# A change to a kernel

A Trainium2 kernel in Tile. Each change is traced through the code before it is run; then its result is given, and at the end why.

## The inputs

From the reference program:

~~~python
D_MODEL = 2048
BATCH = 1
SEQ = 256
DEPTH = 1
MIX_WIDTH = D_MODEL
HGRN_WIDTH = MIX_WIDTH // 2
HGRN_DK = 128
HGRN_HEADS = HGRN_WIDTH // HGRN_DK
HGRN_DV = HGRN_WIDTH // HGRN_HEADS
HGRN_CHUNK = 64
MLA_WIDTH = MIX_WIDTH - HGRN_WIDTH
MLA_V_DIM = 128
MLA_HEADS = MLA_WIDTH // MLA_V_DIM
MLA_NOPE = 128
MLA_ROPE = 64
MLA_QK = MLA_NOPE + MLA_ROPE
Q_LORA = D_MODEL // 4
KV_LORA = D_MODEL // 8
ATTN_BLOCK = 128
ROPE_BASE = 10000.0
IN_COLS = 4 * HGRN_WIDTH + Q_LORA + KV_LORA + MLA_ROPE
N_GROUPS = 4
EXPERTS_PER_GROUP = 8
N_EXPERTS = N_GROUPS * EXPERTS_PER_GROUP
TOP_K_IN_GROUP = 2
D_EXPERT = D_MODEL // 4
MOE_BLOCK = 256
EPS = 1e-6
kernel_name = "hymba_hgrn2_mla_hmoe_adaln"
~~~

The reference program's inputs, by name, type and shape:

~~~text
x: float32 [1, 256, 2048]
c: float32 [1, 2048]
positions: int32 [1, 256]
w_ada: float32 [1, 2048, 12288]
b_ada: float32 [1, 12288]
norm1_g: float32 [1, 2048]
w_in: float32 [1, 2048, 4928]
hgrn_lb_logits: float32 [2, 1024]
hgrn_onorm_g: float32 [1, 128]
q_a_norm_g: float32 [1, 512]
w_q_up: float32 [1, 512, 1536]
kv_a_norm_g: float32 [1, 256]
w_kv_up: float32 [1, 256, 2048]
q_norm_g: float32 [1, 192]
k_norm_g: float32 [1, 192]
attn_onorm_g: float32 [1, 128]
w_out: float32 [1, 2048, 2048]
norm2_g: float32 [1, 2048]
w_group: float32 [1, 2048, 4]
b_group: float32 [1, 4]
w_router: float32 [1, 2048, 32]
b_router: float32 [1, 32]
w_gate: float32 [1, 32, 2048, 512]
w_up: float32 [1, 32, 2048, 512]
w_down: float32 [1, 32, 512, 2048]
~~~

## The kernel

This version passes the check below. Parts that the changes do not touch are left out, as marked.

~~~python
from contextlib import ExitStack
import numpy as np
import concourse.bass as bass
import concourse.tile as tile
from concourse import mybir
from concourse._compat import with_exitstack
F32 = mybir.dt.float32
F32R = mybir.dt.float32r
I32 = mybir.dt.int32
AF = mybir.ActivationFunctionType
OP = mybir.AluOpType
AX = mybir.AxisListType
PSUM = bass.MemoryType.PSUM
P = 128
D = 2048
RING, NARENA, NTEMP, NSPLIT, RING2 = 5, 14, (8, 6), 4, 2
SPREAD = (1, 4, 7, 5, 5, 3, 1, 1, 1, 1, 1, 1, 0)
EARLY = {33: 1}
AHEAD = 3
T = 256
NE = 32
SL = 32
EPS = 1e-6
MAGIC = 12582912.0
NEG = -3.0e38
C_ID, C_TRI64, C_TRI, C_MASK, C_IOTA, C_IOTM, C_FREQ, C_RESET = (
    0, 128, 256, 384, 640, 672, 704, 736)
C_W = 992
P_C, P_N1, P_N2, P_QA, P_KVA, P_QN, P_KN, P_HO, P_AO, P_LB, P_BA = (
    0, 16, 32, 48, 52, 54, 55, 56, 57, 58, 74)
P_W = 154
R_QPE, R_KPE, R_B = 0, 64, 128
R_W = 164
@with_exitstack
def tile_hybrid_layer(ctx, tc, A, out):
    nc = tc.nc
    V, S, G, PE = nc.vector, nc.scalar, nc.gpsimd, nc.tensor
    cpool = ctx.enter_context(tc.tile_pool(name="consts", bufs=1))
    small = ctx.enter_context(tc.tile_pool(name="small", bufs=5))
    ringA = ctx.enter_context(tc.tile_pool(name="ringA", bufs=RING))
    arena = ctx.enter_context(tc.tile_pool(name="arena", bufs=NARENA))
    psum = ctx.enter_context(tc.tile_pool(name="psum", bufs=1, space=PSUM))
    late = ExitStack()
    ctx.enter_context(late)
    dram = ctx.enter_context(tc.tile_pool(name="dram", bufs=1, space=bass.MemoryType.DRAM))
    tmp_stack = ExitStack()
    split_stack = ExitStack()
    splits = split_stack.enter_context(tc.tile_pool(name="splits", bufs=NSPLIT, side="right"))
    temps = tmp_stack.enter_context(tc.tile_pool(name="temps", bufs=1))
    uid = [0]
    def nm(s):
        uid[0] += 1
        return f"{s}_{uid[0]}"
    def big(shape, name, dt=F32):
        return arena.tile(shape, dt, tag="s", name=nm(name))
    def tmp(shape, name, dt=F32):
        large = int(np.prod(shape[1:])) > 512
        return temps.tile(shape, dt, tag="s" if large else "h", bufs=NTEMP[not large], name=nm(name))
    def sm(n, name="sm"):
        return small.tile([P, n], F32, tag=f"sm{n}", bufs=5 if n < 32 else 3 if n == 64 else 1, name=nm(name))
    def pm(name="pm"):
        return psum.tile([P, 512], F32, tag="m", bufs=3, name=nm(name))
    def pw(name="pw"):
        return psum.tile([P, 512], F32, tag="w", bufs=4, name=nm(name))
    def bc(ap, shape):
        return ap.to_broadcast(shape)
    cst = cpool.tile([P, C_W], F32, name="cst")
    pc = cpool.tile([P, P_W], F32, name="pc")
    pr = cpool.tile([P, R_W], F32, name="pr")
    pos_i = cpool.tile([P, 2], I32, name="pos_i")
    nc.sync.dma_start(pc, A["pcol"])
    nc.sync.dma_start(pos_i, A["pos"])
    ident = cst[:, C_ID:C_ID + 128]
    ones = cpool.tile([P, 128], F32, name="ones")
    G.memset(ones, 1.0)
    tri64 = cst[:, C_TRI64:C_TRI64 + 128]
    reset = cst[:, C_RESET:C_RESET + 256]
    tri = cst[:, C_TRI:C_TRI + 128]
    mask2 = cst[:, C_MASK:C_MASK + 256]
    iota = cst[:, C_IOTA:C_IOTA + 32]
    iotm = cst[:, C_IOTM:C_IOTM + 32]
    pairs = [(2, 3), (4, 5), (6, 7), (8, 9), (0, 1)]
    ad1 = [("ad1", h, c) for h in range(2) for c in range(2)]
    adt = [("adt", kt) for kt in range(4, 16)]
    mods = [("ada", b, ch) for b in ("g1", "m2", "g2") for ch in range(8)] + [("at2", kt) for kt in range(8, 16)]
    last = [[("win", 3, (0, 1))], [("qup", 0), ("kvup", 0), ("win", 3, (2, 3))], [("win", 3, (4, 5))],
            [("qup", 1), ("kvup", 1), ("win", 3, (6, 7))], [("win", 3, (8, 9))]]
    last += [[("wout", 0, j)] for j in range(4)]
    items = ad1[:2]
    def merge(ws, bs):
        done = 0
        for i, w in enumerate(ws):
            items.append(w)
            want = min(len(bs), -(-(i + 1) * len(bs) // len(ws)))
            items.extend(bs[done:want])
            done = want
    merge([("wh", 0, p) for p in pairs], ad1[2:])
    merge([("wh", 1, p) for p in pairs], adt[:4])
    for q in range(1, 3):
        merge([("win", q, p) for p in pairs], adt[4 * q:4 * q + 4])
    late_mods = iter(mods)
    items = [x for i, it in enumerate(items) for x in [it] + [next(late_mods) for _ in range(EARLY.get(i, 0))]]
    for ws, n in zip(last + [[("wout", 1, j)] for j in range(4)], SPREAD):
        items += ws + [next(late_mods) for _ in range(n)]
    assert not list(late_mods)
    experts = [(k, e, q) for e in range(NE) for k, q in (("gu", 0), ("gu", 1), ("gu", 2), ("gu", 3), ("dn", 0), ("dn", 1))]
    items += experts
    index = {it: i for i, it in enumerate(items)}
    def source(it):
        k = it[0]
        if k == "ad1":
            return A["w_ada_1"][it[1], it[2]], 4096
        if k == "adt":
            return A["w_ada_t"][it[1] - 4], 4096
        if k == "wh":
            if it[2] == (0, 1):
                return A["w_in_1h"][it[1]], 1664
            return A["w_in_h"][it[1], it[2][0] // 2 - 1], 2048
        if k == "ada":
            return A["w_ada"][("g1", "m2", "g2").index(it[1]), it[2]], 4096
        if k == "at2":
            return A["w_ada_t2"][it[1] - 8], 4096
        if k == "win":
            if it[2] == (0, 1):
                return A["w_in_1"][it[1] - 1], 3328
            return A["w_in"][it[1] - 1, it[2][0] // 2 - 1], 4096
        if k == "qup":
            return A["w_q_up"][it[1]], 3072
        if k == "kvup":
            return A["w_kv_up"][it[1]], 2048
        if k == "wout":
            return A["w_out"][1 - it[1], it[2]], 4096
        if k == "gu":
            return A["w_gu"][it[1], it[2]], 4096
        return A["w_down"][it[1], it[2]], 4096
    ring = {"next": 0, "cap": [[ringA, RING, 0]], "tile": {}, "limit": len(items)}
    def ring_fill():
        while ring["next"] < ring["limit"]:
            slot = next((c for c in ring["cap"] if c[2] < c[1]), None)
            if slot is None:
                return
            slot[2] += 1
            i = ring["next"]
            src, cols = source(items[i])
            t = slot[0].tile([P, 4096], F32, tag="w", name=nm("wch"))
            nc.sync.dma_start(t[:, :cols], src)
            ring["tile"][i] = (t, slot)
            ring["next"] = i + 1
    def ring_get(it):
        i = index[it]
        assert i in ring["tile"], ("ring order", it, items[ring["next"]])
        return ring["tile"][i][0]
    def ring_done(it):
        t, slot = ring["tile"].pop(index[it])
        slot[2] -= 1
        ring_fill()
    def log_exp_tables(inst):
        load = S.preload_act_table_set("natural_log_exp_and_others")
        tc.add_manual_dep(load.ins, inst.ins.name, mybir.DependencyInfo(mybir.DependencyClass.NoSync, mybir.DependencyReason.DATA),
                          reason="tables")
    def rsqrt(ms, n):
        l = sm(n)
        S.activation(l, ms, AF.Ln)
        y = sm(n)
        S.activation(y, l, AF.Exp, scale=-0.5)
        t = sm(n)
        V.tensor_mul(t, y, y)
        V.tensor_mul(t, t, ms)
        V.tensor_scalar(t, t, -0.5, 1.5, op0=OP.mult, op1=OP.add)
        V.tensor_mul(y, y, t)
        return y
    gate = cpool.tile([P, D], F32, name="gate")
    crow = tmp([1, 1024], "crow"), tmp([1, 1024], "crow")
    for h in range(2):
        nc.scalar.dma_start(crow[h], A["crow"][:, 1024 * h:1024 * h + 1024])
    xx = [tmp([P, 4, 256], "x") for _ in range(4)]
    for j in range(4):
        nc.sync.dma_start(xx[j], A["xT"][:, 4 * j:4 * j + 4])
    ring["limit"] = 3
    ring_fill()
    brow = big([P, 512], "brow")
    nc.scalar.dma_start(brow[0:128:32], A["b_g"])
    nc.sync.dma_start(cst, A["cst"])
    ring["limit"] = len(items)
    ring_fill()
    S.dma_start(pr, A["prow"])
    ca = cpool.tile([P, 16], F32, name="ca")
    cin = pc[:, P_C:P_C + 16]
    S.activation(ca, cin, AF.Sigmoid)
    V.tensor_mul(ca, ca, cin)
    one_row = cpool.tile([1, P], F32, name="one_row")
    V.memset(one_row, 1.0)
    for h in range(4):
        ps = pm("pc")
        PE.matmul(ps, one_row, crow[h // 2][:, 512 * (h % 2):512 * (h % 2) + 512], start=True, stop=True)
        g = gate[:, 512 * h:512 * h + 512]
        i = S.activation(g, ps, AF.Sigmoid)
        if h == 3:
            log_exp_tables(i)
        V.tensor_mul(g, g, ps)
    acc = {}
    rows = cpool.tile([P, 512], F32, name="rows")
    sh1 = cpool.tile([P, 16], F32, name="sh1")
    a1 = cpool.tile([P, 16], F32, name="a1")
    sh2 = cpool.tile([P, 16], F32, name="sh2")
    a2 = cpool.tile([P, 16], F32, name="a2")
    g1 = cpool.tile([P, 16], F32, name="g1")
    def ad1_chunk(h, c):
        w = ring_get(("ad1", h, c))
        if c == 0:
            acc["1"] = psum.tile([P, 512], F32, tag="a", bufs=1, name=nm("pad1"))
            V.memset(acc["1"], 0.0)
        for i in range(8):
            j, kt = i % 4, 8 * c + i
            PE.matmul(acc["1"][32 * j:32 * j + 1, :], ca[:, kt:kt + 1], w[:, 512 * i:512 * i + 512],
                      start=kt < 4, stop=kt >= 12)
        ring_done(("ad1", h, c))
        if c == 0:
            return
        S.activation(rows, acc["1"], AF.Copy)
        ps = pm("pcol1")
        for n in range(4):
            PE.matmul(ps[:, n:n + 1], rows[:, 128 * n:128 * n + 128], ones[:, 0:1], start=True, stop=True)
        mod_shift(sh1[:, 2 * h:2 * h + 2], ps[:, 0:2], P_BA + 2 * h, 2)
        mod_scale(a1[:, 2 * h:2 * h + 2], ps[:, 2:4], P_BA + 16 + 2 * h, P_N1 + 2 * h, 2)
    def adt_chunk(it, sh, a, b, gain):
        w = ring_get(it)
        i = it[1]
        r = sm(2, "adt")
        for k in range(2):
            wk = w[:, 2048 * k:2048 * k + 2048]
            with tc.high_priority(-120):
                V.scalar_tensor_tensor(wk, wk, 1.0, gate, op0=OP.mult, op1=OP.mult, accum_out=r[:, k:k + 1])
        ring_done(it)
        mod_shift(sh[:, i:i + 1], r[:, 0:1], b + i, 1)
        mod_scale(a[:, i:i + 1], r[:, 1:2], b + 16 + i, gain + i, 1)
    def mod_shift(dst, src, b, n):
        V.tensor_add(dst, src, pc[:, b:b + n])
    def mod_scale(dst, src, b, gain, n):
        V.tensor_add(dst, src, pc[:, b:b + n])
        V.scalar_tensor_tensor(dst, dst, 1.0, pc[:, gain:gain + n], op0=OP.add, op1=OP.mult)
    def ada_chunk(b, ch):
        w = ring_get(("ada", b, ch))
        if ch == 0:
            acc[b] = psum.tile([P, 512], F32, tag="a", bufs=1, name=nm("pada"))
            V.memset(acc[b], 0.0)
        for k in range(2):
            kt = 2 * ch + k
            for j in range(4):
                o = D * k + 512 * j
                PE.matmul(acc[b][32 * j:32 * j + 1, :], ca[:, kt:kt + 1], w[:, o:o + 512], start=kt == 0, stop=kt == 15)
        ring_done(("ada", b, ch))
        if ch == 7:
            ada_end(b)
    def ada_end(b):
        if b == "g2":
            for j in range(4):
                V.tensor_add(brow[32 * j:32 * j + 1], brow[32 * j:32 * j + 1], acc[b][32 * j:32 * j + 1])
            return
        S.activation(rows, acc[b], AF.Copy)
        pt = pm("pcol")
        for i in range(4):
            PE.transpose(pt[:, 128 * i:128 * i + 128], rows[:, 128 * i:128 * i + 128], ident)
        t = sm(16)
        V.tensor_copy(t.rearrange("p (j s) -> p s j", j=4), pt.rearrange("p (s q) -> p s q", s=4)[:, :, 0:128:32])
        if b == "g1":
            mod_shift(g1, t, P_BA + 64, 16)
        else:
            mod_shift(sh2[:, 0:8], t[:, 0:8], P_BA + 32, 8)
            mod_scale(a2[:, 0:8], t[:, 8:16], P_BA + 48, P_N2, 8)
    def norm1():
        sq = [big([P, 1024], "sq") for _ in range(4)]
        flat = [x.rearrange("p a b -> p (a b)") for x in xx]
        for j in range(4):
            if j < 2:
                S.activation(sq[j], flat[j], AF.Square)
            else:
                V.tensor_mul(sq[j], flat[j], flat[j])
        V.tensor_add(sq[0], sq[0], sq[1])
        V.tensor_add(sq[2], sq[2], sq[3])
        V.tensor_add(sq[0], sq[0], sq[2])
        V.tensor_add(sq[1][:, :512], sq[0][:, :512], sq[0][:, 512:])
        ps = pm("pss")
        for i in range(2):
            PE.matmul(ps[:, :256], ones, sq[1][:, 256 * i:256 * i + 256], start=i == 0, stop=i == 1)
        ms, y, t = sq[2][:, 0:256], sq[2][:, 256:512], sq[2][:, 512:768]
        V.tensor_scalar(ms, ps[:, :256], 1.0 / D, EPS, op0=OP.mult, op1=OP.add)
        S.activation(t, ms, AF.Ln)
        S.activation(y, t, AF.Exp, scale=-0.5)
        V.tensor_mul(t, y, y)
        V.tensor_mul(t, t, ms)
        V.tensor_scalar(t, t, -0.5, 1.5, op0=OP.mult, op1=OP.add)
        V.tensor_mul(y, y, t)
        for j in range(4):
            for r in range(2):
                v = xx[j][:, 2 * r:2 * r + 2]
                V.tensor_mul(v, v, bc(y[:, None, :], [P, 2, 256]))
    posf = sm(2)
    rope = cpool.tile([P, 2, 2, 32], F32, name="rope")
    cos, sin = rope[:, 0], rope[:, 1]
    def rotary():
        V.tensor_copy(posf, pos_i)
        ang, kk = tmp([P, 64], "ang"), tmp([P, 64], "kk")
        for t in range(2):
            V.tensor_scalar(ang[:, 32 * t:32 * t + 32], cst[:, C_FREQ:C_FREQ + 32], posf[:, t:t + 1], None, op0=OP.mult)
        TWO_PI = 2.0 * np.pi
        c1 = 6.28125
        c2 = float(np.float32(np.round((TWO_PI - c1) * 2.0 ** 22) / 2.0 ** 22))
        c3 = float(np.float32(TWO_PI - c1 - c2))
        for w in range(2):
            V.tensor_scalar(kk, ang, 1.0 / TWO_PI, 0.25 if w == 0 else 0.0, op0=OP.mult, op1=OP.add)
            V.tensor_scalar(kk, kk, MAGIC, MAGIC, op0=OP.add, op1=OP.subtract)
            r = tmp([P, 64], "rr")
            V.scalar_tensor_tensor(r, kk, -c1, ang, op0=OP.mult, op1=OP.add)
            V.scalar_tensor_tensor(r, kk, -c2, r, op0=OP.mult, op1=OP.add)
            V.scalar_tensor_tensor(r, kk, -c3, r, op0=OP.mult, op1=OP.add)
            if w == 0:
                V.tensor_scalar(r, r, float(np.pi / 2), 3.14159250, op0=OP.add, op1=OP.min)
            else:
                V.tensor_scalar(r, r, 3.14159250, None, op0=OP.min)
            V.tensor_scalar(r, r, -3.14159250, None, op0=OP.max)
            last = S.activation(rope[:, w], r.rearrange("p (t i) -> p t i", t=2), AF.Sin)
        log_exp_tables(last)
    act = {}
    def make_h(p):
        q, r = divmod(p, 2)
        if r == 0:
            act[q] = (big([P, 4, 256], "hhi", F32R), big([P, 4, 256], "hlo", F32R))
        hi, lo = act[q]
        sl = slice(2 * r, 2 * r + 2)
        for i in range(2):
            kt = 2 * p + i
            h = xx[q][:, 2 * r + i]
            S.activation(h, h, AF.Identity, scale=a1[:, kt:kt + 1], bias=sh1[:, kt:kt + 1])
        S.activation(hi[:, sl], xx[q][:, sl], AF.Copy)
        V.tensor_sub(lo[:, sl], xx[q][:, sl], hi[:, sl])
    lbc = cpool.tile([P, 16], F32, name="lbc")
    def forget_bound():
        mx8, e0, e1 = sm(8), sm(8), sm(8)
        l0, l1 = pc[:, P_LB:P_LB + 8], pc[:, P_LB + 8:P_LB + 16]
        V.tensor_tensor(mx8, l0, l1, op=OP.max)
        V.tensor_sub(e0, l0, mx8)
        V.tensor_sub(e1, l1, mx8)
        S.activation(e0, e0, AF.Exp)
        S.activation(e1, e1, AF.Exp)
        V.tensor_add(e1, e0, e1)
        V.reciprocal(e1, e1)
        V.tensor_mul(lbc[:, 0:8], e0, e1)
        V.tensor_scalar(lbc[:, 8:16], lbc[:, 0:8], -1.0, 1.0, op0=OP.mult, op1=OP.add)
    proj = {}
    def dense(wt, ncol, kts, lhs, end, turned=False):
        ps = [pw("pacc") for _ in range(2)]
        for i, kt in enumerate(kts):
            w = wt[:, i * ncol:i * ncol + ncol]
            s = splits.tile([P, 2, 512], F32R, tag="s", name=nm("split"))
            S.activation(s[:, 0, :ncol], w, AF.Copy)
            V.tensor_sub(s[:, 1, :ncol], w, s[:, 0, :ncol])
            hi, lo = lhs(kt)
            first, stop = i == 0, kt == kts[-1]
            if turned:
                for h in range(4):
                    c = slice(128 * h, 128 * h + 128)
                    o = ps[h // 2][:, 256 * (h % 2):256 * (h % 2) + 256]
                    PE.matmul(o, s[:, 0, c], hi, start=first and h % 2 == 0, stop=False, skip_group_check=True)
                    PE.matmul(o, s[:, 0, c], lo, start=False, stop=False, skip_group_check=True)
                    PE.matmul(o, s[:, 1, c], hi, start=False, stop=stop, skip_group_check=True)
                continue
            for t in range(2):
# ... lines 369 to 374 left out
    def w_in(it):
        k, q, ns = it
        wt = ring_get(it)
        kts = range(4 * q, 4 * q + 4) if k == "win" else range(2 * q, 2 * q + 2)
        fresh = kts[0] == 0
        off = 0
        for n in ns:
            ncol = 320 if n == 1 else 512
            def lhs(kt):
                hi, lo = act[kt // 4]
                return hi[:, kt % 4], lo[:, kt % 4]
            def end(ps):
                if fresh:
                    proj[n] = big([P, 2, 512], "proj")
                for t in range(2):
                    if fresh:
                        S.activation(proj[n][:, t, :ncol], ps[t][:, :ncol], AF.Copy)
                    else:
                        V.tensor_add(proj[n][:, t, :ncol], proj[n][:, t, :ncol], ps[t][:, :ncol])
# ... lines 394 to 397 left out
    def mix_out(ps, gain, hi, lo, t):
        c = slice(128 * t, 128 * t + 128)
        p4 = ps.rearrange("p (a b) -> p a b", a=4)
        S.activation(hi[:, :, c], p4, AF.Copy, scale=gain)
        V.scalar_tensor_tensor(lo[:, :, c], p4, gain, hi[:, :, c], op0=OP.mult, op1=OP.subtract)
    def head_rstd(o_sb):
        ms = sm(8)
        for t in range(2):
            sq = tmp([P, 512], "sq")
            S.activation(sq, o_sb[:, t], AF.Square)
            V.tensor_reduce(ms[:, 4 * t:4 * t + 4], sq.rearrange("p (a b) -> p a b", a=4), AX.X, OP.add)
        V.tensor_scalar(ms, ms, 1.0 / 128, EPS, op0=OP.mult, op1=OP.add)
        return rsqrt(ms, 8)
# ... lines 411 to 432 left out
        S.activation(kn, d1, AF.Exp, scale=-1.0)
# ... lines 434 to 439 left out
        V.scalar_tensor_tensor(d1, q, qs, d1, op0=OP.mult, op1=OP.mult)
        V.tensor_mul(d3, d3, f)
        V.scalar_tensor_tensor(b, q, qs, b, op0=OP.mult, op1=OP.mult)
# ... lines 443 to 465 left out
        for src, d, u, dst in ((s1, 1, ub, s2), (s2, 2, uc, s3)):
# ... lines 467 to 493 left out
        it = ("wout", half, j)
        def lhs(kt):
            hi, lo = mixT[2 - 2 * half + kt // 4]
            return hi[:, kt % 4], lo[:, kt % 4]
        def end(ps):
            for h in range(4):
                m = xt[j][:, h]
                V.scalar_tensor_tensor(m, ps[h // 2][:, 256 * (h % 2):256 * (h % 2) + 256], g1[:, 4 * j + h:4 * j + h + 1],
                                       m, op0=OP.mult, op1=OP.add)
            if half:
                xt_ready(j)
# ... lines 505 to 507 left out
        dense(ring_get(it), 512, range(8), lhs, end, turned=True)
# ... lines 509 to 511 left out
    def router_load():
        wr2["w"] = big([P, 16, 36], "wr")
        S.dma_start(wr2["w"], A["w_r"])
        v = cpool.tile([P, 36], F32, name="rv")
        V.memset(v, 0.0)
        wr2["v"] = v
        wr2["t"] = []
    def router_begin():
        wr2["ps"] = pm("plog")
    def router_weights(q):
        wr, v = wr2["w"], wr2["v"]
        if q % 2 == 0:
            wr2["t"].append(big([P, 8, 128], "wr2"))
            G.memset(wr2["t"][-1], 0.0)
        k = slice(4 * q, 4 * q + 4)
        V.tensor_mul(wr2["t"][q // 2][:, 4 * (q % 2):4 * (q % 2) + 4, :36], wr[:, k], bc(a2[:, k, None], [P, 4, 36]))
        for kt in range(4 * q, 4 * q + 4):
            V.scalar_tensor_tensor(v, wr[:, kt], sh2[:, kt:kt + 1], v, op0=OP.mult, op1=OP.add)
        if q < 3:
            return
        ps = pm("prb")
        PE.matmul(ps[:, :36], ones, v, start=True, stop=True)
        rb = cpool.tile([P, 36], F32, name="rb")
        V.tensor_add(rb, ps[:, :36], pr[:, R_B:R_B + 36])
        wr2["b"] = rb
# ... lines 537 to 559 left out
        ps = wr2["ps"]
# ... lines 561 to 564 left out
    def x2_rows(j):
        x2[j] = big([P, 2, 512], "x2")
        for t in range(2):
            ps = pw("px2")
            for i in range(4):
                PE.transpose(ps[:, 128 * i:128 * i + 128], xt[j][:, i, 128 * t:128 * t + 128], ident)
            S.activation(x2[j][:, t], ps, AF.Copy)
    def mla_pre():
# ... lines 573 to 584 left out
        M["sskpe"] = cpool.tile([P, 2], F32, name="sskpe")
# ... lines 586 to 607 left out
        kr = cpool.tile([P, 2, 64], F32, name="kr")
# ... lines 609 to 616 left out
    M = {}
    def rot(dst, src, n):
        a, b = src[:, :, :, 0:32], src[:, :, :, 32:64]
        co = bc(cos[:, :, None, :], [P, 2, n, 32])
        si = bc(sin[:, :, None, :], [P, 2, n, 32])
        t1 = tmp([P, 2, n, 32], "rot1")
        t2 = tmp([P, 2, n, 32], "rot2")
# ... lines 624 to 630 left out
    def mla(g):
# ... lines 632 to 641 left out
        def keep(dst, n, o):
            def end(ps):
                for t in range(2):
                    S.activation(dst[:, t], ps[t][:, :n], AF.Copy)
                    if o is None:
                        continue
                    sq = tmp([P, 512], "sq")
                    S.activation(sq[:, :n], ps[t][:, :n], AF.Square)
                    V.tensor_reduce(ss[:, o + 4 * t:o + 4 * t + 4], sq[:, :n].rearrange("p (a b) -> p a b", a=4), AX.X, OP.add)
            return end
# ... lines 652 to 699 left out
        for t, hs in ((0, (0, 1, 2, 3)), (1, (0, 1)), (1, (2, 3))):
# ... lines 701 to 716 left out
            for a, h in enumerate(hs):
                S.activation(s[:, a], s[:, a], AF.Exp, bias=mx[:, a:a + 1],
                             accum_out=den[:, 4 * t + h:4 * t + h + 1])
            ps = pm("ppT")
            sf = s.rearrange("p a b -> p (a b)")
            for i in range(4):
                PE.transpose(ps[:, 128 * i:128 * i + 128], sf[:, 128 * i:128 * i + 128], ident)
            pT = tmp([P, 512], "pT")
            V.tensor_copy(pT, ps)
            if po[t] is None:
                po[t] = pm("pov")
            for a, h in enumerate(hs):
                for k in range(nk):
# ... lines 730 to 738 left out
        V.tensor_mul(o4, o4, bc(r[:, :, None], [P, 8, 128]))
        hi, lo = big([P, 4, 256], "mhi", F32R), big([P, 4, 256], "mlo", F32R)
        mixT[2 + g] = (hi, lo)
        for t in range(2):
            ps = pm("pmt")
            for h in range(4):
                PE.transpose(ps[:, 128 * h:128 * h + 128], o[:, t, 128 * h:128 * h + 128], ident)
            mix_out(ps, pc[:, P_AO:P_AO + 1], hi, lo, t)
    def close_temps():
        nonlocal moe
        tmp_stack.close()
        ringB = late.enter_context(tc.tile_pool(name="ringB", bufs=RING2))
        moe = late.enter_context(tc.tile_pool(name="moe", bufs=2))
        ring["cap"].append([ringB, RING2, 0])
        ring_fill()
    moe = None
    after = {
        ("ad1", 0, 0): norm1,
        ("wh", 0, (6, 7)): rotary,
        ("wh", 0, (0, 1)): forget_bound,
        ("win", 3, (0, 1)): mla_pre,
        ("win", 3, (4, 5)): lambda: (router_load(), hgrn(0)),
        ("win", 3, (8, 9)): lambda: hgrn(1),
        ("ada", "m2", 7): lambda: (router_weights(0), router_weights(1)),
        ("at2", 11): lambda: router_weights(2),
        ("at2", 15): lambda: router_weights(3),
        ("wout", 0, 1): close_temps,
        ("wout", 0, 3): router_begin,
    }
    for it in items[:index[("gu", 0, 0)]]:
        if it[0] == "ad1":
            ad1_chunk(it[1], it[2])
        elif it[0] == "adt":
            adt_chunk(it, sh1, a1, P_BA, P_N1)
        elif it[0] == "at2":
            adt_chunk(it, sh2, a2, P_BA + 32, P_N2)
        elif it[0] == "ada":
            ada_chunk(it[1], it[2])
        elif it[0] in ("win", "wh"):
# ... lines 778 to 782 left out
        if it in after:
            after[it]()
        if it[0] == "adt" and it[1] % 2 == 1:
            make_h(it[1] // 2)
        elif it[0] == "ad1" and it[2] == 1:
            make_h(it[1])
    split_stack.close()
    ringC = late.enter_context(tc.tile_pool(name="ringC", bufs=1, side="right"))
    ring["cap"].append([ringC, 1, 0])
    ring_fill()
    ms = sm(2)
    V.tensor_scalar(ms, wr2["ps"][:, 256:258], 1.0 / D, EPS, op0=OP.mult, op1=OP.add)
# ... lines 795 to 797 left out
        V.scalar_tensor_tensor(lg[:, t], wr2["ps"][:, 128 * t:128 * t + 36], r2[:, t:t + 1], wr2["b"], op0=OP.mult, op1=OP.add)
    for j in range(4):
        x2_rows(j)
    def first_max(vals, n):
        m = sm(2, "mx")
        V.tensor_reduce(m, vals, AX.X, OP.max)
        q = sm(2 * n, "eq").rearrange("p (t e) -> p t e", t=2)
        V.tensor_tensor(q, vals, bc(m[:, :, None], [P, 2, n]), op=OP.is_equal)
        V.tensor_mul(q, q, bc(iotm[:, None, :n], [P, 2, n]))
        f = sm(2, "ft")
        V.tensor_reduce(f, q, AX.X, OP.min)
        V.tensor_tensor(q, bc(iotm[:, None, :n], [P, 2, n]), bc(f[:, :, None], [P, 2, n]), op=OP.is_equal)
        return q, m
# ... lines 811 to 815 left out
    for t in range(2):
        junk = sm(4)
        S.activation(junk, gl[:, t], AF.Exp, bias=ng[:, t:t + 1], accum_out=pg[:, t:t + 1])
    V.reciprocal(pg, pg)
    V.tensor_scalar(goh, goh, -1.0, -NEG, op0=OP.add, op1=OP.mult)
# ... lines 821 to 824 left out
    V.scalar_tensor_tensor(el, oh1, NEG, el, op0=OP.mult, op1=OP.add)
    oh2, m2 = first_max(el, 32)
    dd = sm(2)
    V.tensor_sub(dd, m2, m1)
    S.activation(dd, dd, AF.Exp)
    wa = sm(2)
    V.tensor_scalar_add(wa, dd, 1.0)
    V.reciprocal(wa, wa)
    V.tensor_mul(wa, wa, pg)
    wb = sm(2)
    V.tensor_mul(wb, wa, dd)
    W = cpool.tile([P, 2, 32], F32, name="W")
    sel = cpool.tile([P, 2, 32], F32, name="sel")
    rank = cpool.tile([P, 2, 32], F32, name="rank")
    V.tensor_add(sel, oh1, oh2)
    V.tensor_mul(oh1, oh1, bc(wa[:, :, None], [P, 2, 32]))
    V.tensor_mul(oh2, oh2, bc(wb[:, :, None], [P, 2, 32]))
    V.tensor_add(W, oh1, oh2)
    ps = pm("prank")
    PE.matmul(ps[:, 0:32], tri, sel[:, 0], start=True, stop=True)
    PE.matmul(ps[:, 32:64], ones, sel[:, 0], start=True, stop=False)
    PE.matmul(ps[:, 32:64], tri, sel[:, 1], start=False, stop=True)
    V.scalar_tensor_tensor(rank, ps[:, 0:64].rearrange("p (t e) -> p t e", t=2), 1.0, sel, op0=OP.add, op1=OP.mult)
    V.tensor_scalar(rank, rank, -1.0, None, op0=OP.add)
    rmax = sm(2)
    V.tensor_reduce(rmax[:, 0:1], rank.rearrange("p t e -> p (t e)"), AX.X, OP.max)
    ps = pm("prm")
    PE.transpose(ps[0:1, :128], rmax[:, 0:1], ident)
    V.tensor_reduce(rmax[0:1, 1:2], ps[0:1, :128], AX.X, OP.max)
    V.tensor_scalar(rmax[0:1, 1:2], rmax[0:1, 1:2], 1.0 / SL, 0.5 / SL - 0.5, op0=OP.mult, op1=OP.add)
    V.tensor_scalar(rmax[0:1, 1:2], rmax[0:1, 1:2], MAGIC, MAGIC, op0=OP.add, op1=OP.subtract)
    rounds = cpool.tile([1, 1], I32, name="rounds")
    V.tensor_copy(rounds, rmax[0:1, 1:2])
    XT, PWT = {}, {}
    def gate_rows():
        for j in range(4):
            ps = pw("pg2")
            PE.matmul(ps, ones[32 * j:32 * j + 1, :], brow[32 * j:32 * j + 1], start=True, stop=True, tile_position=(32 * j, 0))
            S.activation(gate[:, 512 * j:512 * j + 512], ps, AF.Copy)
    def dispatch(G4):
        oh = moe.tile([P, 2, 4, SL], F32, tag="oh", bufs=2, name=nm("oh"))
        es = slice(4 * G4, 4 * G4 + 4)
        V.tensor_tensor(oh, bc(rank[:, :, es, None], [P, 2, 4, SL]), bc(iota[:, None, None, :], [P, 2, 4, SL]),
                        op=OP.is_equal)
        ohr = moe.tile([P, 2, 4, SL], F32, tag="ohr", bufs=1, name=nm("ohr"))
        for t in range(2):
            V.tensor_scalar(ohr[:, t], oh[:, t], r2[:, t:t + 1], None, op0=OP.mult)
        V.tensor_mul(oh, oh, bc(W[:, :, es, None], [P, 2, 4, SL]))
        yield
        xt = [big([P, 8, 128], "XT") for _ in range(2)]
        XT[G4] = xt
        for q in range(4):
            ps = pm("pgat")
            for i in range(4):
                kt = 4 * q + i
                for t in range(2):
                    PE.matmul(ps[:, 128 * i:128 * i + 128], x2[kt // 4][:, t, 128 * (kt % 4):128 * (kt % 4) + 128],
                              ohr[:, t], start=t == 0, stop=t == 1)
            for i in range(4):
                kt = 4 * q + i
                dst, src = xt[kt // 8][:, kt % 8], ps[:, 128 * i:128 * i + 128]
                S.activation(dst, src, AF.Identity, bias=sh2[:, kt:kt + 1], scale=a2[:, kt:kt + 1])
            yield
        pt = moe.tile([P, 256], F32, tag="pwt", bufs=2, name=nm("pwt"))
        ps = pm("ppwt")
        for t in range(2):
            PE.transpose(ps[:, 128 * t:128 * t + 128], oh[:, t], ident)
        V.tensor_copy(pt, ps[:, :256])
        PWT[G4] = pt
        yield
    accx = [None] * 4
    def combine(G4, Y4, js=range(4)):
        for j in js:
            if G4 == 0:
                accx[j] = big([P, 2, 512], "accx")
            for t in range(2):
                ps = pw("pcmb")
                PE.matmul(ps, PWT[G4][:, 128 * t:128 * t + 128], Y4[j // 2][:, 512 * (j % 2):512 * (j % 2) + 512],
                          start=True, stop=True)
                V.tensor_add(accx[j][:, t], (x2 if G4 == 0 else accx)[j][:, t], ps)
            if G4 == 7:
                nc.scalar.dma_start(out[:, :, 512 * j:512 * j + 512], accx[j])
    H = {}
    def hidden(gu):
        sg = moe.tile([P, 128], F32, tag="sg", bufs=2, name=nm("sgu"))
        S.activation(sg, gu[:, 0:128], AF.Silu)
        hid = moe.tile([P, 128], F32, tag="hid", bufs=2, name=nm("hid"))
        V.tensor_mul(hid, sg, gu[:, 128:256])
        ps = pm("phT")
        PE.transpose(ps[:, :128], hid, ident)
        H["T"] = moe.tile([P, 128], F32, tag="hT", bufs=2, name=nm("hT"))
        S.activation(H["T"], ps[:, :128], AF.Copy)
    def down(q, w, Y, r):
        py = pw("py")
        for kt in range(4):
            for j in range(4):
                PE.matmul(py[32 * j:32 * j + 32, :256], H["T"][:, 32 * kt:32 * kt + 32],
                          w[:, 1024 * kt + 256 * j:1024 * kt + 256 * j + 256], start=kt == 0, stop=kt == 3)
        for j in range(4):
            c = 1024 * q + 256 * j
            V.tensor_mul(Y[q][r:r + 32, 256 * j:256 * j + 256], py[32 * j:32 * j + 32, :256], gate[32 * j:32 * j + 32, c:c + 256])
# ... lines 926 to 957 left out
    ecnt = cpool.tile([P, 1], F32, name="ecnt")
# ... lines 959 to 961 left out
    with tc.For_i(0, n_rounds, 1):
        V.tensor_scalar(rank, rank, -float(SL), None, op0=OP.add)
        V.memset(ecnt, 0.0)
        with tc.For_i(0, NE, 1) as ei:
# ... lines 966 to 978 left out
            for kt in range(16):
                ps = pm("pgo")
                for t in range(2):
                    PE.matmul(ps[:, :SL], x2[kt // 4][:, t, 128 * (kt % 4):128 * (kt % 4) + 128], ohr[:, t],
                              start=t == 0, stop=t == 1)
                S.activation(XTo[:, kt], ps[:, :SL], AF.Identity, bias=sh2[:, kt:kt + 1], scale=a2[:, kt:kt + 1])
            pt = moe.tile([P, 256], F32, tag="pwt", bufs=2, name=nm("pwto"))
            ps = pm("ppo")
            for t in range(2):
                PE.transpose(ps[:SL, 128 * t:128 * t + 128], oh[:, t], ident)
            V.tensor_copy(pt[:SL], ps[:SL, :256])
            gu = pm("pguo")
            for q in range(4):
                w = ringA.tile([P, 4096], F32, tag="w", name=nm("wo"))
                nc.sync.dma_start(w, A["w_gu"][bass.ds(ei, 1), q].rearrange("e p c -> p (e c)"))
                for i in range(4):
                    kt = 4 * q + i
# ... lines 996 to 999 left out
            for q in range(2):
                w = ringA.tile([P, 4096], F32, tag="w", name=nm("wo"))
                nc.sync.dma_start(w, A["w_down"][bass.ds(ei, 1), q].rearrange("e p c -> p (e c)"))
                down(q, w, Yo, 0)
            for j in range(4):
                for t in range(2):
                    ps = pw("pco")
                    PE.matmul(ps, pt[:SL, 128 * t:128 * t + 128], Yo[j // 2][0:32, 512 * (j % 2):512 * (j % 2) + 512],
                              start=True, stop=True)
                    V.tensor_add(accx[j][:, t], accx[j][:, t], ps)
        for j in range(4):
            nc.scalar.dma_start(out[:, :, 512 * j:512 * j + 512], accx[j])
def _consts():
    c = np.zeros((P, C_W), np.float32)
    i = np.arange(128)
    s, t = i[:, None], i[None, :]
    same = (s // 64) == (t // 64)
    c[:, C_ID:C_ID + 128] = np.eye(128)
    c[:, C_TRI64:C_TRI64 + 128] = same * (s <= t)
    c[:, C_TRI:C_TRI + 128] = s < t
    c[:, C_MASK + 128:C_MASK + 256] = np.where(t <= s, 0.0, NEG)
    c[:, C_IOTA:C_IOTA + 32] = np.arange(32)
    c[:, C_IOTM:C_IOTM + 32] = np.arange(32) - 100.0
    c[:, C_RESET:C_RESET + 256] = np.arange(256) % 64 != 0
    c[:, C_FREQ:C_FREQ + 32] = (np.float32(10000.0) ** (-np.arange(0, 64, 2, dtype=np.float32) / np.float32(64))).astype(np.float32)
    return c
def _layout(i):
    ac = np.ascontiguousarray
    col = lambda v: np.asarray(v).reshape(-1, P).T
    row = lambda v: np.broadcast_to(np.asarray(v).reshape(1, -1), (P, np.asarray(v).size))
    L = {}
    L["cst"] = _consts()
    L["xT"] = ac(np.asarray(i["x"])[0].T.reshape(16, P, T).transpose(1, 0, 2))
    L["pos"] = ac(np.asarray(i["positions"])[0].reshape(2, P).T)
    lbl = np.asarray(i["hgrn_lb_logits"])
    qn, kn = np.asarray(i["q_norm_g"])[0], np.asarray(i["k_norm_g"])[0]
    L["pcol"] = ac(np.concatenate(
        [col(i["c"]), col(i["norm1_g"]), col(i["norm2_g"]), col(i["q_a_norm_g"]), col(i["kv_a_norm_g"]),
         col(qn[:128]), col(kn[:128]), col(i["hgrn_onorm_g"]), col(i["attn_onorm_g"]), col(lbl[0]), col(lbl[1])], axis=1))
    L["prow"] = ac(np.concatenate(
        [row(qn[128:]), row(kn[128:]), row(i["b_group"]), row(i["b_router"])], axis=1))
    wr = np.concatenate([np.asarray(i["w_group"])[0], np.asarray(i["w_router"])[0]], axis=1)
    L["w_r"] = ac(wr.reshape(16, P, 36).transpose(1, 0, 2))
    wa = np.asarray(i["w_ada"])[0].reshape(16, P, 6, 2048)
    ba = np.asarray(i["b_ada"])[0].reshape(6, 2048)
    sh1, sc1, g1, sh2, sc2, g2 = range(6)
    L["pcol"] = ac(np.concatenate([L["pcol"]] + [col(ba[k]) for k in (sh1, sc1, sh2, sc2, g1)], axis=1))
    L["crow"] = np.asarray(i["c"]).reshape(1, D)
    L["b_g"] = ac(ba[g2].reshape(4, 512))
    wt = lambda b: wa[:, :, b].reshape(D, 16, P).transpose(1, 2, 0)
    L["w_ada_t"] = np.stack([wt(sh1), wt(sc1)], axis=2).reshape(16, P, 4096)[4:]
    L["w_ada_t2"] = np.stack([wt(sh2), wt(sc2)], axis=2).reshape(16, P, 4096)[8:]
    t = np.stack([wa[:, :, b, :512].reshape(2, 8, P, 2, 256) for b in (sh1, sc1)], axis=4)
    L["w_ada_1"] = ac(t.transpose(3, 0, 2, 1, 4, 5)).reshape(2, 2, P, 4096)
    blocks = [wa[:, :, g1], np.concatenate([wa[:, :, sh2, :1024], wa[:, :, sc2, :1024]], axis=2), wa[:, :, g2]]
    L["w_ada"] = np.stack([b.reshape(8, 2, P, 2048).transpose(0, 2, 1, 3) for b in blocks]).reshape(3, 8, P, 4096)
    w = np.asarray(i["w_in"])[0].reshape(16, P, 4928).transpose(1, 0, 2)
    cols = [slice(4096, 4608), slice(4608, 4928)]
    for g in range(2):
        for o in (1024, 3072, 2048, 0):
            cols.append(slice(o + 512 * g, o + 512 * g + 512))
    t = np.empty((4, 4, P, 2, 4, 512), np.float32)
    for q in range(4):
        for p in range(4):
            for k in range(2):
                t[q, p, :, k] = w[:, 4 * q:4 * q + 4, cols[2 + 2 * p + k]]
    L["w_in"] = t.reshape(4, 4, P, 4096)[1:]
    L["w_in_h"] = ac(t[0].reshape(4, P, 2, 2, 2, 512).transpose(3, 0, 1, 2, 4, 5)).reshape(2, 4, P, 2048)
    L["w_in_1h"] = np.stack([np.concatenate(
        [w[:, 2 * h:2 * h + 2, cols[k]].reshape(P, -1) for k in range(2)], axis=1) for h in range(2)])
    L["w_in_1"] = np.stack([np.concatenate(
        [w[:, 4 * q:4 * q + 4, cols[k]].reshape(P, -1) for k in range(2)], axis=1) for q in range(1, 4)])
    w = np.asarray(i["w_q_up"])[0].reshape(4, P, 2, 4, 192)
    L["w_q_up"] = np.stack([np.concatenate(
        [w[:, :, g, :, :128].transpose(1, 0, 2, 3).reshape(P, 2048), w[:, :, g, :, 128:].transpose(1, 0, 2, 3).reshape(P, 1024)],
        axis=1) for g in range(2)])
    w = np.asarray(i["w_kv_up"])[0].reshape(2, P, 2, 4, 2, 128)
    L["w_kv_up"] = ac(w.transpose(2, 1, 4, 0, 3, 5)).reshape(2, P, 2048)
    w = np.asarray(i["w_out"])[0].reshape(2, 8, P, 4, 512)
    L["w_out"] = ac(w.transpose(0, 3, 2, 1, 4)).reshape(2, 4, P, 4096)
    t = np.empty((NE, 4, P, 4, 4, 2, 128), np.float32)
    for k, name in enumerate(("w_gate", "w_up")):
        w = np.asarray(i[name])[0].reshape(NE, 4, 4, P, 4, 128)
        t[:, :, :, :, :, k, :] = w.transpose(0, 1, 3, 2, 4, 5)
    L["w_gu"] = t.reshape(NE, 4, P, 4096)
    w = np.asarray(i["w_down"])[0].reshape(NE, 4, P, 2, 1024)
    L["w_down"] = ac(w.transpose(0, 3, 2, 1, 4)).reshape(NE, 2, P, 4096)
    return L
def kernel(**inputs):
# ... lines 1089 to 1092 left out
    for name, a in _layout(inputs).items():
        arrays[f"in_{name}_dram"] = a
        aps[name] = nc.dram_tensor(f"in_{name}_dram", a.shape, mybir.dt.from_np(a.dtype), kind="ExternalInput").ap()
    out = nc.dram_tensor("out_0_dram", (2, P, D), F32, kind="ExternalOutput").ap()
# ... lines 1097 to 1101 left out
~~~

## The check

Each version is built for the chip and then run in the instruction-level simulator with its race detector on. The run must end, and the outputs must be finite and agree with the reference within bounds. A version can fail by a data race, a semaphore race, a deadlock, NaN or inf, wrong values, a read of memory that it has not written, or a refusal by the build. The simulator fills memory that was never written with NaN and refuses most reads of bytes that still belong to an earlier tile. Tile gives a tile its slot at its first write; tiles of one tag take their slots in the order in which the code first writes them, while other ready work may be reordered; a deadlock over slots is found when the kernel is built.

## Change 1, to the kernel above

~~~diff
--- before.py
+++ after.py
@@ -14,7 +14,7 @@
 P = 128
 D = 2048
 RING, NARENA, NTEMP, NSPLIT, RING2 = 5, 14, (8, 6), 4, 2
-SPREAD = (1, 4, 7, 5, 5, 3, 1, 1, 1, 1, 1, 1, 0)
+SPREAD = (1, 4, 7, 6, 6, 3, 1, 1, 1, 1, 0, 0, 0)
 EARLY = {33: 1}
 AHEAD = 3
 T = 256
@@ -23,12 +23,13 @@
 EPS = 1e-6
 MAGIC = 12582912.0
 NEG = -3.0e38
-C_ID, C_TRI64, C_TRI, C_MASK, C_IOTA, C_IOTM, C_FREQ, C_RESET = (
-    0, 128, 256, 384, 640, 672, 704, 736)
-C_W = 992
+C_ID, C_TRI64, C_TRI, C_MASK, C_IOTA, C_IOTM, C_FREQ, C_RESET, C_SEL = (
+    0, 128, 256, 384, 640, 672, 704, 736, 992)
+C_W = 994
 P_C, P_N1, P_N2, P_QA, P_KVA, P_QN, P_KN, P_HO, P_AO, P_LB, P_BA = (
     0, 16, 32, 48, 52, 54, 55, 56, 57, 58, 74)
-P_W = 154
+P_POS = 154
+P_W = 156
 R_QPE, R_KPE, R_B = 0, 64, 128
 R_W = 164
 @with_exitstack
@@ -67,9 +68,7 @@
     cst = cpool.tile([P, C_W], F32, name="cst")
     pc = cpool.tile([P, P_W], F32, name="pc")
     pr = cpool.tile([P, R_W], F32, name="pr")
-    pos_i = cpool.tile([P, 2], I32, name="pos_i")
     nc.sync.dma_start(pc, A["pcol"])
-    nc.sync.dma_start(pos_i, A["pos"])
     ident = cst[:, C_ID:C_ID + 128]
     ones = cpool.tile([P, 128], F32, name="ones")
     G.memset(ones, 1.0)
@@ -82,7 +81,8 @@
     pairs = [(2, 3), (4, 5), (6, 7), (8, 9), (0, 1)]
     ad1 = [("ad1", h, c) for h in range(2) for c in range(2)]
     adt = [("adt", kt) for kt in range(4, 16)]
-    mods = [("ada", b, ch) for b in ("g1", "m2", "g2") for ch in range(8)] + [("at2", kt) for kt in range(8, 16)]
+    mods = [("ada", b, ch) for b, n in (("g1", 8), ("m2", 8), ("m3", 4), ("g2", 8)) for ch in range(n)]
+    mods += [("at2", kt) for kt in range(12, 16)]
     last = [[("win", 3, (0, 1))], [("qup", 0), ("kvup", 0), ("win", 3, (2, 3))], [("win", 3, (4, 5))],
             [("qup", 1), ("kvup", 1), ("win", 3, (6, 7))], [("win", 3, (8, 9))]]
     last += [[("wout", 0, j)] for j in range(4)]
@@ -106,6 +106,13 @@
     experts = [(k, e, q) for e in range(NE) for k, q in (("gu", 0), ("gu", 1), ("gu", 2), ("gu", 3), ("dn", 0), ("dn", 1))]
     items += experts
     index = {it: i for i, it in enumerate(items)}
+    def in_order(inst, before):
+        tc.add_manual_dep(inst.ins, before.ins.name, mybir.DependencyInfo(mybir.DependencyClass.NoSync, mybir.DependencyReason.DATA),
+                          reason="order")
+    def log_exp_tables(inst):
+        load = S.preload_act_table_set("natural_log_exp_and_others")
+        in_order(load, inst)
+        return load
     def source(it):
         k = it[0]
         if k == "ad1":
@@ -117,9 +124,11 @@
                 return A["w_in_1h"][it[1]], 1664
             return A["w_in_h"][it[1], it[2][0] // 2 - 1], 2048
         if k == "ada":
+            if it[1] == "m3":
+                return A["w_ada_3"][it[2]], 4096
             return A["w_ada"][("g1", "m2", "g2").index(it[1]), it[2]], 4096
         if k == "at2":
-            return A["w_ada_t2"][it[1] - 8], 4096
+            return A["w_ada_t2"][it[1] - 12], 4096
         if k == "win":
             if it[2] == (0, 1):
                 return A["w_in_1"][it[1] - 1], 3328
@@ -143,7 +152,9 @@
             i = ring["next"]
             src, cols = source(items[i])
             t = slot[0].tile([P, 4096], F32, tag="w", name=nm("wch"))
-            nc.sync.dma_start(t[:, :cols], src)
+            load = nc.sync.dma_start(t[:, :cols], src)
+            if i == 0:
+                in_order(load, ring["behind"])
             ring["tile"][i] = (t, slot)
             ring["next"] = i + 1
     def ring_get(it):
@@ -154,10 +165,6 @@
         t, slot = ring["tile"].pop(index[it])
         slot[2] -= 1
         ring_fill()
-    def log_exp_tables(inst):
-        load = S.preload_act_table_set("natural_log_exp_and_others")
-        tc.add_manual_dep(load.ins, inst.ins.name, mybir.DependencyInfo(mybir.DependencyClass.NoSync, mybir.DependencyReason.DATA),
-                          reason="tables")
     def rsqrt(ms, n):
         l = sm(n)
         S.activation(l, ms, AF.Ln)
@@ -170,16 +177,14 @@
         V.tensor_mul(y, y, t)
         return y
     gate = cpool.tile([P, D], F32, name="gate")
-    crow = tmp([1, 1024], "crow"), tmp([1, 1024], "crow")
-    for h in range(2):
-        nc.scalar.dma_start(crow[h], A["crow"][:, 1024 * h:1024 * h + 1024])
+    crow = big([P, 2, 512], "crow")
+    nc.scalar.dma_start(crow[0:128:32], A["crow"])
     xx = [tmp([P, 4, 256], "x") for _ in range(4)]
     for j in range(4):
-        nc.sync.dma_start(xx[j], A["xT"][:, 4 * j:4 * j + 4])
-    ring["limit"] = 3
+        x_load = nc.sync.dma_start(xx[j], A["xT"][:, 4 * j:4 * j + 4])
+    ring["behind"] = x_load
+    ring["limit"] = 5
     ring_fill()
-    brow = big([P, 512], "brow")
-    nc.scalar.dma_start(brow[0:128:32], A["b_g"])
     nc.sync.dma_start(cst, A["cst"])
     ring["limit"] = len(items)
     ring_fill()
@@ -188,18 +193,19 @@
     cin = pc[:, P_C:P_C + 16]
     S.activation(ca, cin, AF.Sigmoid)
     V.tensor_mul(ca, ca, cin)
-    one_row = cpool.tile([1, P], F32, name="one_row")
-    V.memset(one_row, 1.0)
     for h in range(4):
         ps = pm("pc")
-        PE.matmul(ps, one_row, crow[h // 2][:, 512 * (h % 2):512 * (h % 2) + 512], start=True, stop=True)
+        PE.matmul(ps, ones[32 * h:32 * h + 1, :], crow[32 * h:32 * h + 1, 0], start=True, stop=True, tile_position=(32 * h, 0))
         g = gate[:, 512 * h:512 * h + 512]
         i = S.activation(g, ps, AF.Sigmoid)
         if h == 3:
-            log_exp_tables(i)
+            tables = log_exp_tables(i)
         V.tensor_mul(g, g, ps)
+    brow = cpool.tile([P, 512], F32, name="brow")
+    G.tensor_copy(brow, crow[:, 1])
     acc = {}
     rows = cpool.tile([P, 512], F32, name="rows")
+    g2row = cpool.tile([P, 512], F32, name="g2row")
     sh1 = cpool.tile([P, 16], F32, name="sh1")
     a1 = cpool.tile([P, 16], F32, name="a1")
     sh2 = cpool.tile([P, 16], F32, name="sh2")
@@ -229,7 +235,7 @@
         r = sm(2, "adt")
         for k in range(2):
             wk = w[:, 2048 * k:2048 * k + 2048]
-            with tc.high_priority(-120):
+            with tc.high_priority(-120 if it[0] == "adt" else -20):
                 V.scalar_tensor_tensor(wk, wk, 1.0, gate, op0=OP.mult, op1=OP.mult, accum_out=r[:, k:k + 1])
         ring_done(it)
         mod_shift(sh[:, i:i + 1], r[:, 0:1], b + i, 1)
@@ -244,6 +250,24 @@
         if ch == 0:
             acc[b] = psum.tile([P, 512], F32, tag="a", bufs=1, name=nm("pada"))
             V.memset(acc[b], 0.0)
+        if b == "m3":
+            for i in range(4):
+                kt = 4 * ch + i
+                for m in range(2):
+                    j, o = 2 * (i % 2) + m, 1024 * i + 512 * m
+                    PE.matmul(acc[b][32 * j:32 * j + 1, :], ca[:, kt:kt + 1], w[:, o:o + 512], start=kt < 2, stop=kt >= 14)
+            ring_done(("ada", b, ch))
+            if ch == 3:
+                S.activation(rows, acc[b], AF.Copy)
+                ps = pm("pcol3")
+                for n in range(4):
+                    PE.matmul(ps[:, 2 * n:2 * n + 2], rows[:, 128 * n:128 * n + 128], cst[:, C_SEL:C_SEL + 2], start=True, stop=True)
+                t = sm(8, "m3")
+                V.tensor_copy(t, ps[:, 0:8])
+                t2 = t.rearrange("p (n b) -> p b n", b=2)
+                mod_shift(sh2[:, 8:12], t2[:, 0], P_BA + 32 + 8, 4)
+                mod_scale(a2[:, 8:12], t2[:, 1], P_BA + 48 + 8, P_N2 + 8, 4)
+            return
         for k in range(2):
             kt = 2 * ch + k
             for j in range(4):
@@ -254,8 +278,7 @@
             ada_end(b)
     def ada_end(b):
         if b == "g2":
-            for j in range(4):
-                V.tensor_add(brow[32 * j:32 * j + 1], brow[32 * j:32 * j + 1], acc[b][32 * j:32 * j + 1])
+            S.activation(g2row, acc[b], AF.Copy)
             return
         S.activation(rows, acc[b], AF.Copy)
         pt = pm("pcol")
@@ -299,7 +322,7 @@
     rope = cpool.tile([P, 2, 2, 32], F32, name="rope")
     cos, sin = rope[:, 0], rope[:, 1]
     def rotary():
-        V.tensor_copy(posf, pos_i)
+        V.tensor_copy(posf, pc[:, P_POS:P_POS + 2].bitcast(I32))
         ang, kk = tmp([P, 64], "ang"), tmp([P, 64], "kk")
         for t in range(2):
             V.tensor_scalar(ang[:, 32 * t:32 * t + 32], cst[:, C_FREQ:C_FREQ + 32], posf[:, t:t + 1], None, op0=OP.mult)
@@ -341,8 +364,8 @@
         V.tensor_tensor(mx8, l0, l1, op=OP.max)
         V.tensor_sub(e0, l0, mx8)
         V.tensor_sub(e1, l1, mx8)
-        S.activation(e0, e0, AF.Exp)
-        S.activation(e1, e1, AF.Exp)
+        in_order(S.activation(e0, e0, AF.Exp), tables)
+        in_order(S.activation(e1, e1, AF.Exp), tables)
         V.tensor_add(e1, e0, e1)
         V.reciprocal(e1, e1)
         V.tensor_mul(lbc[:, 0:8], e0, e1)
@@ -760,7 +783,7 @@
         ("win", 3, (4, 5)): lambda: (router_load(), hgrn(0)),
         ("win", 3, (8, 9)): lambda: hgrn(1),
         ("ada", "m2", 7): lambda: (router_weights(0), router_weights(1)),
-        ("at2", 11): lambda: router_weights(2),
+        ("ada", "m3", 3): lambda: router_weights(2),
         ("at2", 15): lambda: router_weights(3),
         ("wout", 0, 1): close_temps,
         ("wout", 0, 3): router_begin,
@@ -859,7 +882,9 @@
     def gate_rows():
         for j in range(4):
             ps = pw("pg2")
-            PE.matmul(ps, ones[32 * j:32 * j + 1, :], brow[32 * j:32 * j + 1], start=True, stop=True, tile_position=(32 * j, 0))
+            for row in (g2row, brow):
+                PE.matmul(ps, ones[32 * j:32 * j + 1, :], row[32 * j:32 * j + 1], start=row is g2row, stop=row is brow,
+                          tile_position=(32 * j, 0))
             S.activation(gate[:, 512 * j:512 * j + 512], ps, AF.Copy)
     def dispatch(G4):
         oh = moe.tile([P, 2, 4, SL], F32, tag="oh", bufs=2, name=nm("oh"))
@@ -1020,6 +1045,7 @@
     c[:, C_MASK + 128:C_MASK + 256] = np.where(t <= s, 0.0, NEG)
     c[:, C_IOTA:C_IOTA + 32] = np.arange(32)
     c[:, C_IOTM:C_IOTM + 32] = np.arange(32) - 100.0
+    c[:, C_SEL], c[:, C_SEL + 1] = i // 32 % 2 == 0, i // 32 % 2 == 1
     c[:, C_RESET:C_RESET + 256] = np.arange(256) % 64 != 0
     c[:, C_FREQ:C_FREQ + 32] = (np.float32(10000.0) ** (-np.arange(0, 64, 2, dtype=np.float32) / np.float32(64))).astype(np.float32)
     return c
@@ -1030,7 +1056,6 @@
     L = {}
     L["cst"] = _consts()
     L["xT"] = ac(np.asarray(i["x"])[0].T.reshape(16, P, T).transpose(1, 0, 2))
-    L["pos"] = ac(np.asarray(i["positions"])[0].reshape(2, P).T)
     lbl = np.asarray(i["hgrn_lb_logits"])
     qn, kn = np.asarray(i["q_norm_g"])[0], np.asarray(i["k_norm_g"])[0]
     L["pcol"] = ac(np.concatenate(
@@ -1043,12 +1068,14 @@
     wa = np.asarray(i["w_ada"])[0].reshape(16, P, 6, 2048)
     ba = np.asarray(i["b_ada"])[0].reshape(6, 2048)
     sh1, sc1, g1, sh2, sc2, g2 = range(6)
-    L["pcol"] = ac(np.concatenate([L["pcol"]] + [col(ba[k]) for k in (sh1, sc1, sh2, sc2, g1)], axis=1))
-    L["crow"] = np.asarray(i["c"]).reshape(1, D)
-    L["b_g"] = ac(ba[g2].reshape(4, 512))
+    L["pcol"] = ac(np.concatenate([L["pcol"]] + [col(ba[k]) for k in (sh1, sc1, sh2, sc2, g1)]
+                              + [ac(np.asarray(i["positions"])[0].reshape(2, P).T).view(np.float32)], axis=1))
+    L["crow"] = ac(np.stack([np.asarray(i["c"]).reshape(4, 512), ba[g2].reshape(4, 512)], axis=1))
     wt = lambda b: wa[:, :, b].reshape(D, 16, P).transpose(1, 2, 0)
     L["w_ada_t"] = np.stack([wt(sh1), wt(sc1)], axis=2).reshape(16, P, 4096)[4:]
-    L["w_ada_t2"] = np.stack([wt(sh2), wt(sc2)], axis=2).reshape(16, P, 4096)[8:]
+    L["w_ada_t2"] = np.stack([wt(sh2), wt(sc2)], axis=2).reshape(16, P, 4096)[12:]
+    t = np.stack([wa[:, :, b, 1024:1536].reshape(4, 4, P, 512) for b in (sh2, sc2)], axis=3)
+    L["w_ada_3"] = ac(t.transpose(0, 2, 1, 3, 4)).reshape(4, P, 4096)
     t = np.stack([wa[:, :, b, :512].reshape(2, 8, P, 2, 256) for b in (sh1, sc1)], axis=4)
     L["w_ada_1"] = ac(t.transpose(3, 0, 2, 1, 4, 5)).reshape(2, 2, P, 4096)
     blocks = [wa[:, :, g1], np.concatenate([wa[:, :, sh2, :1024], wa[:, :, sc2, :1024]], axis=2), wa[:, :, g2]]
~~~

### Trace

1. The diff, hunk by hunk.
- `SPREAD` moves two late items earlier: ring order.
- `C_SEL=992`, `C_W=994`, `P_POS=154`, `P_W=156`: `cst` and `pc` widen by 2 columns.
- `pos_i` and its DMA go.
- `mods` gains ("m3", 4 chunks); "at2" shrinks to kt 12..15.
- `in_order` is added; `log_exp_tables` moves up and returns the load.
- `source`: `w_ada_3`, and `w_ada_t2` index `-12`.
- `ring_fill`: item 0's load is ordered behind `ring["behind"]`.
- `crow` becomes an arena tile [P,2,512] loaded on `0:128:32`; limit 3 becomes 5; the `brow` DMA goes.
- The "pc" matmuls use `ones` and `crow` rows with `tile_position`; `one_row` goes; `brow` becomes a cpool tile filled by `G.tensor_copy`; `g2row` is new.
- `adt_chunk`: priority -20 for "at2".
- `ada_chunk`: "m3" branch (PSUM tag "a", `rows`, "pcol3", sm8, `sh2`/`a2` 8:12).
- `ada_end`: "g2" copies `acc` into `g2row`.
- `rotary` reads `pc` bitcast to I32.
- `forget_bound`: the Exps are ordered after `tables`.
- `after`: `router_weights(2)` follows ("ada","m3",3).
- `gate_rows`: two accumulating matmuls per j.
- `_consts` and `_layout`: selector columns, positions in `pcol`, stacked `crow`, `w_ada_3`.

2. Does the item count hold? `mods` has 8+8+4+8+4 = 32. `SPREAD` sums 1+4+7+6+6+3+1+1+1+1 = 31, and `EARLY` adds 1, so `assert not list(late_mods)` is met. `items` before the insertion has 2+7+9+9+9 = 36 entries, so index 33 exists. `zip` pairs 5+4+4 = 13 groups with 13 counts.

3. Are modulations ready before use? Cumulative mods: 1 (early), 2, 6, 13, 19, 25, 28, 29, 30, 31, 32. g1 is mods 1..8, m2 9..16, m3 17..20, g2 21..28, at2 29..32. `router_load` runs after ("win",3,(4,5)), with 6 mods done; `router_weights(0)` comes at mod 16, (2) at mod 20, (3) at mod 32, which follows ("wout",1,0). `g1` is complete in the third group, before any "wout". `wr2["b"]` is first read in printed code after the loop. Any use of `wr2["t"]` in `xt_ready` is left out. The tag "a" tile with `bufs=1` is used by m2, m3, g2 strictly in turn, each read out before the next memset.

4. Who writes `crow`? The only writer is `nc.scalar.dma_start(crow[0:128:32], A["crow"])`. The source has shape (4,2,512): index 0 is `c`, index 1 is `ba[g2]`. The destination is partitions 0, 32, 64, 96, each 2×512 floats. The other 124 partitions of the slot get no write; `crow` is the first `big` tile, so nothing wrote the slot earlier.

5. Do the "pc" matmuls stay on written rows? h=0 reads `crow[0:1,0]`, h=2 `crow[64:65,0]`, h=3 `crow[96:97,0]`, with `ones` on the same partition and `tile_position=(32*h,0)`. The Trainium skill, "TensorE: Matmul & The Clock Gate", requires the row position to equal the operands' start partition: it does. Each h has its own `pm` tile; h=3 takes the slot of h=0 after its readers, which themselves waited for matmul 0. These reads are covered.

6. Does the new copy stay on written rows? `G.tensor_copy(brow, crow[:, 1])` has no partition slice: it reads 128 partitions × 512 floats at byte offset 2048 of each row. Both operands are SBUF, so GpSimd is a legal engine. Of those 128 rows, step 4 shows 4 written. The old code touched `brow` only as `brow[32 * j:32 * j + 1]`, in `ada_end` and `gate_rows`, so it never read the gaps. No memset of `crow` precedes the copy. The copy therefore reads 124×512 floats of never-written SBUF on every schedule, as soon as the `crow` DMA lands, and carries the NaN fill into `brow`.

7. Does that fill reach an output? `gate_rows` reads `row[32 * j:32 * j + 1]` only, with a contraction of one partition: j=0 row 0, j=3 row 96, all real data. The NaN rows of `brow` have no later printed reader. The exposure is the copy itself, a read of memory the kernel has not written, which the check lists as a failure; the output values would be unaffected.

8. Is `gate_rows` sound otherwise? `S.activation(g2row, acc[b], AF.Copy)` reads all 128 partitions of `acc`, which `V.memset(acc[b], 0.0)` wrote in full. The two matmuls share one row tile and one bank, `start` on `g2row`, `stop` on `brow`, giving their sum: the former `tensor_add` result.

9. Is the "m3" arithmetic right? `w_ada_3[ch]` has axes (P, i, b, 512), so the offset is `1024*i + 512*m`. Quadrant j = 2·(kt%2)+m: kt 0 gives j 0,1; kt 1 gives j 2,3, both with `start`; kt 14 and 15 carry `stop`. The Trainium skill, "PSUM — Partial Sum Buffer", states that groups in different quadrants of one bank are independent, so the four starts do not clear each other. Selector column 0 is 1 on quadrants 0 and 2 (m=0, sh2), column 1 on quadrants 1 and 3 (sc2); unwritten partitions hold the memset zero. `ps[:, 2n:2n+2]` are single start-and-stop matmuls, so later starts clear bits only and keep data. `t2[:, 0][n]` is sh2 column 1024+128n+p, kt 8+n; the biases `P_BA+40`, `P_BA+56` and gain `P_N2+8` match. "at2" kt 12 maps to `w_ada_t2[0]`, kt 15 to [3].

10. Positions: `pcol` is 74+80 = 154 columns plus 2, matching `P_W`. `.view(np.float32)` yields two columns for 4-byte integers, as the former `I32` tile implies; the DMA moves bits unchanged and `bitcast(I32)` restores them. As floats these are subnormals, finite.

11. Can the new orderings deadlock? `ring["behind"]` is set before the first `ring_fill`. Limit 5 equals `RING`, so five loads are issued without a slot wait, and `cst` follows them on the sync queue. `tables` depends on the h=3 Sigmoid, which needs `crow`, `ones` and the slot of h=0 (step 5); the Exps of `forget_bound` come later in code, which forms no cycle. `crow` leaves the arena after the copy, whereas the old `brow` held its slot until `gate_rows`, so arena pressure falls.

12. Space: cpool gains `brow` and `g2row`, 2048 bytes each per partition, and loses `one_row` (512) and `pos_i`: about 3.5 KiB more. The full total depends on tiles in left-out code (hgrn, mla, the expert loop) and cannot be formed, so a refusal for space remains possible and unshown.

13. Weighing. A space refusal would come first, but the printed lines do not establish it. The fault certain on every schedule is step 6: `G.tensor_copy(brow, crow[:, 1])` reads 124 partitions that `crow[0:128:32]` never filled, near the start of the run. It may be reported as an unwritten read or as NaN on the way; the run survives only if that read goes unreported, since step 7 keeps the NaN from the outputs. The forecast is a failure by a read of never-written memory.

Verdict before the run: it reads memory that it has not written, or goes out of bounds (chance of passing: 22 in 100).

### Result

The version read memory that it had not written, or went out of bounds.

~~~text
RuntimeError: Attempt to read data for sbuf tensor crow_1_85 (id: 11) accessed memory that's partially uninitialized
~~~

## Trying a fix

Step 6 of the trace found this fault. The message's tensor `crow_1_85` is the `crow` tile, and "partially uninitialized" fits the 4 loaded rows among the 128 that `G.tensor_copy(brow, crow[:, 1])` reads. The repair must copy only partitions 0, 32, 64 and 96.

~~~diff
--- before.py
+++ after.py
@@ -203,5 +203,6 @@
         V.tensor_mul(g, g, ps)
     brow = cpool.tile([P, 512], F32, name="brow")
-    G.tensor_copy(brow, crow[:, 1])
+    for j in range(4):
+        G.tensor_copy(brow[32 * j:32 * j + 1], crow[32 * j:32 * j + 1, 1])
     acc = {}
     rows = cpool.tile([P, 512], F32, name="rows")
~~~

The four copies read exactly the rows that the `crow` DMA fills, and write exactly the rows that `gate_rows` reads, so `brow` needs no other data. No tile, byte of space or DMA is added; GpSimd runs three more small copies on disjoint partitions. The build already passed with the larger pools. The remaining risk is a later fault in the m3 path or the reordered modulations, which steps 2, 3 and 9 make unlikely. Chance of passing: 90 in 100.

The patched version passed the check.

The pass confirms that the whole-tile copy was the fault and that nothing behind it stops the run; the patched version was not run on a chip. The patch cures it: the unwritten rows are no longer read. It gives up one instruction for four. The cause's "must copy only partitions 0, 32, 64 and 96" is too strong: a memset of `crow` before its DMA would also do. No run tested the other hunks alone.

## Why change 1 failed

The deciding rule comes from the message: the simulator refuses a copy whose source access pattern covers unwritten bytes, whether or not the values are used later. The original kernel also loaded `brow[0:128:32]` sparsely; there every read was sliced as `brow[32 * j:32 * j + 1]`.

By the printed code only the checker objects: on a chip the copy would move stale bytes into `brow` rows that no printed instruction reads (not run).

The trace in hindsight. Step 6 decided it, resting on the count of four written partitions in step 4. Its last clause is false: the copy carried no NaN fill into `brow`, since the read was refused; the NaN rows of step 7 fall with it. Step 6's "touched `brow` only as" passes over the old load into `brow[0:128:32]`; it holds for the reads. The message settles the doubt of step 13: the fault was reported as an unwritten read. It also settles step 12: the build found space, since the simulator ran. Step 3 left the use of `wr2["t"]` in `xt_ready` to left-out lines, and step 10 inferred 4-byte positions from the former `I32` tile. The patched version keeps those lines, the "m3" branch, the positions in `pcol`, the new orderings and the new `gate_rows`, so what steps 3 and 8 to 11 say of them is consistent with a pass. It also keeps `crow` in the arena and copies from it, as step 11 has it, though no run measured the arena pressure. The trace named no second fault.

To carry over. When a tile is loaded on strided partitions such as `[0:128:32]` and a change adds a reader of it, compare that reader's partition range with all that has been written by then, by the load or by another write such as a memset. A whole-tile copy is refused while any byte that it reads is unwritten, even where the extra rows are never used.
